# A change to a kernel

A Trainium2 kernel in raw Bass. Each change is traced through the code before it is run; then its result is given, and at the end why.

## The inputs

From the reference program:

~~~python
D_MODEL = 1024
BATCH = 1
SEQ = 256
DEPTH = 1
DEC_BATCH = 8
DEC_SEQ = 4
PAST_LEN = 1024
PAGE_SIZE = 128
ATTN_WIDTH = D_MODEL // 2
SSM_WIDTH = D_MODEL - ATTN_WIDTH
HEAD_DIM = 64
N_HEADS = ATTN_WIDTH // HEAD_DIM
DILATED_GROUPS = ((128, 1), (512, 4), (2048, 16))
MAX_WINDOW = max(w for w, _ in DILATED_GROUPS)
SSM_GROUP = 16
N_SSM_GROUPS = SSM_WIDTH // SSM_GROUP
SSM_STATE = 64
MIX_IN = 3 * ATTN_WIDTH + SSM_WIDTH
N_EXPERTS = 32
TOP_K = 4
D_FF = D_MODEL
SWIGLU_LIMIT = 7.0
SWIGLU_ALPHA = 1.702
MOE_BLOCK = 128
RMS_EPS = 1e-5
NEG_INF = -1e30
kernel_name = "hymba_dilated_s5_moe_step"
~~~

## The kernel

This version passes the check below. Parts that the changes do not touch are left out, as marked.

~~~python
from contextlib import ExitStack
import numpy as np
import concourse.bass as bass
from concourse import mybir
F32 = mybir.dt.float32
I32 = mybir.dt.int32
U32 = mybir.dt.uint32
ALU = mybir.AluOpType
ACT = mybir.ActivationFunctionType
AX = mybir.AxisListType.X
P = 128
D = 1024
J = D // P
SEQ, NB, NSEQ = 256, 8, 4
NS = NB * NSEQ
NTOK = SEQ + NS
TILES = [(0, P), (P, P), (SEQ, NS)]
# ... lines 18 to 21 left out
NEXP, TOPK, DFF = 32, 4, 1024
CAP = 32
NQ = D // (P // CAP)
CHUNKS = -(-NTOK // CAP)
NI = 16
HALF = SEQ // 2
EPS = 1e-5
ALPHA, LIMIT = 1.702, 7.0
# ... lines 30 to 37 left out
NPIECE = 12
NSLOT = 20
TURNS = 5
C_ID, C_GM, C_TRI, C_BP, C_BS, C_IOTA, C_QM = 0, 128, 256, 384, 768, 1600, 1984
C_STACK = 2048
C_TIE, C_PLACE, C_COL = 2080, 2112, 2144
C_ALL = 2146
APART = C_ALL - C_BP
FIXED = 2
# ... lines 47 to 51 left out
def constants():
# ... lines 53 to 63 left out
    for half in range(2):
        at = C_BS + 512 + 160 * half
        c[:, at:at + P] = window_bias(qpos - (16 * (r % 32) + r // 32)[None, :])
        s = np.arange(NS)[None, :]
        same = (half * 4 + p // 8 % 4) == s // NSEQ
        c[:, at + P:at + 160] = np.where(same, window_bias(qpos - (PAST + s % NSEQ)), NEG)
    c[:, C_IOTA:C_IOTA + 384] = np.arange(384)
    c[:, C_GM:C_GM + P] = (f // 16) % 2 == p // 64
    k = np.arange(NB * 8)[None, :]
    c[:, C_QM:C_QM + NB * 8] = (k % 8 // 2 == k // 8 % 4) & (k % 2 == p // 64)
    c[:, C_STACK:C_STACK + NEXP] = p % NEXP == np.arange(NEXP)
    e = np.arange(NEXP)
    tie = np.where(e < FIXED, 1e5 - e, NEXP - 1 - e)
    c[:, C_TIE:C_TIE + NEXP] = tie
    c[0:NEXP, C_COL], c[0:NEXP, C_COL + 1] = tie, e
    c[:, C_PLACE:C_PLACE + NEXP] = places()
    return c
def places():
    spread = sorted(range(NEXP - FIXED), key=lambda i: int(format(i + 1, "05b")[::-1], 2))
    rank = list(range(NEXP))
    for r, i in enumerate(spread):
        rank[FIXED + i] = FIXED + r
    return np.array(rank)
def decoder_step(nc, I, O):
    with ExitStack() as ctx:
# ... lines 89 to 108 left out
        ident = con[:, C_ID:C_ID + P]
# ... lines 110 to 113 left out
        stack = con[:, C_STACK:C_STACK + NEXP]
        x = sb("x", [P, 3, D])
        accT = sb("accT", [P, J, NTOK])
# ... lines 117 to 120 left out
        xn = uni[:, 0:3 * D].rearrange("p (t d) -> p t d", t=3)
# ... lines 122 to 124 left out
        def moe_buf(n):
            at[0] += n
            return uni[:, at[0] - n:at[0]]
        sel = moe_buf(3 * CAP).rearrange("p (t s) -> p t s", t=3)
        selg = moe_buf(3 * P).rearrange("p (t q s) -> p t q s", t=3, s=CAP)
        pick = moe_buf(CAP)
        xs = moe_buf(NQ)
# ... lines 132 to 138 stand in the diff
        b1_rows = uni[:, 6464:6464 + 512]
        e_tmp = tmp[:, 0:2048].rearrange("p (a i t) -> p a i t", a=2, i=NI)
        scb = uni[:, 4608:5376].rearrange("p (b n) -> p b n", b=2)
        prb = uni[:, 5376:6144].rearrange("p (b n) -> p b n", b=2)
        ptb = uni[:, 6144:6912].rearrange("p (b n) -> p b n", b=2)
# ... lines 144 to 151 left out
        b2_rows = kvr_flat[0:3 * NEXP, 2048:2048 + D]
        g_last = kvr_flat[:, 2048:2048 + D]
# ... lines 154 to 189 left out
        wr = low_buf(J * NEXP).rearrange("p (j e) -> p j e", j=J)
        vec = sb("vec", [P, 64])
        gmx, dsk, bgl, gat, gss = (vec[:, 0:8], vec[:, 8:12], vec[:, 12:16], vec[:, 16:20], vec[:, 20:24])
        bro = sb("bro", [P, NEXP])
        ones = sb("ones", [P, P])
# ... lines 195 to 198 left out
        lgT = uni[:, 4608:4608 + NTOK]
        kvb = kvg.rearrange("p (b t) -> p b t", b=4)
        st = sb("st", [P, 96])
        gT = sb("gT", [3 * NEXP, P])
        rt_s = routing[:, 0:576].rearrange("p (t k e) -> p t k e", t=3, k=6)
# ... lines 204 to 206 left out
        cnt = sb("cnt", [P, NEXP], I32)
        blk_n = sb("blk_n", [P, NEXP], I32)
        nblk = sb("nblk", [P, 2, NEXP])
        names_o = sb("names_o", [P, NEXP], I32)
        put = oh[0:NEXP, 0, :, :]
        rank = st[0:NEXP, 80:84]
        tie_row, place_row = con[0:NEXP, C_TIE:C_TIE + NEXP], con[0:NEXP, C_PLACE:C_PLACE + NEXP]
        tie_col, name_col = con[0:NEXP, C_COL:C_COL + 1], con[0:NEXP, C_COL + 1:C_COL + 2]
        ps = ctx.enter_context(nc.psum_tensor("ps", [P, 8, 512], F32))
        names = """x con prm win0 win1 wglu wout late gff kload0 kload1 vload0 vload1 vload2 vload3 out ss ms
# ... lines 217 to 226 stand in the diff
        def bc(ap, shape):
            return ap.broadcast_to(shape)
        def keys_to(n):
            rt = n % 5
            return kT4[:, :, P * rt:P * rt + P] if rt < 4 else kT1[:, :, 0:P]
        block = ctx.enter_context(nc.Block())
        def slot(turn, k):
            return slots[(NPIECE * turn + k) % NSLOT]
        def landed(turn, k):
            return s_w[(NPIECE * turn + k) % NSLOT]
# ... lines 237 to 246 left out
        def run_experts(eng, block_of, named=False):
            done = eng.alloc_register()
            eng.reg_mov(done, 0)
            def expert(turn, e, before):
                count = eng.value_load(cnt[0:1, bass.ds(e, 1)], min_val=1, max_val=NTOK)
                name = expert_at(eng, e) if named else None
                with eng.Fori(0, 2 * CAP, CAP) as p:
                    with eng.If(count > p):
                        with eng.Fori(p, 2 * p + CAP, CAP) as o:
                            with eng.If(count > 2 * o - p):
                                with eng.Fori(2 * o - p, 6 * o - 4 * p + CAP, CAP) as c:
                                    with eng.If(count > c):
                                        n = eng.snap(done, min_val=0, max_val=NEXP * CHUNKS)
                                        first = nc.s_assert_within(c, 0, CHUNKS * CAP - CAP, skip_runtime_bounds_check_because="p, o, c of the three loops give 0; 1, 2; 3 to 8 times CAP")
                                        block_of(n, turn, name, before, first)
                                        eng.reg_add(done, done, 1)
            with nc.Fori(0, NEXP // TURNS, engines=[eng.engine], hint_back_edge=eng is nc.tensor) as g:
                for turn in range(TURNS):
# ... lines 265 to 271 stand in the diff
            sp.dma_start(x[0:NS, 2, :], I["x_sample"].rearrange("b t d -> (b t) d")).then_inc(S["x"], 16)
            sp.dma_start(con[:, 0:2 * P], I["con"][:, 0:2 * P]).then_inc(S["con"], 16)
            def small(dst, src):
                sp.dma_start(dst, src).then_inc(S["prm"], 16)
            def late(dst, src):
                sp.dma_start(dst, src).then_inc(S["late"], 16)
            wv = I["w_in"][0].rearrange("(p j) (g n) -> p g j n", j=J, g=4)
            with nc.allow_non_contiguous_dma(reason="parameters of a few hundred words"):
                sp.dma_start(gmx, I["norm_mix_g"][0].rearrange("(p j) -> p j", j=J)).then_inc(S["gmx"], 16)
                small(ld[0:NI, 0:2], I["ssm_log_dt"][0].rearrange("(i g) -> i g", g=2))
# ... lines 282 to 296 left out
            sp.dma_start(con[:, 2 * P:], I["con"][:, 2 * P:]).then_inc(S["con_rest"], 16)
            for g in range(3):
                sp.dma_start(w_in[:, g, :, :], wv[:, g]).then_inc(S["win1"], 16)
            sp.dma_start(w_glu[:, :, :], I["w_glu"][0].rearrange("(j p) n -> p j n", p=P)).then_inc(S["wglu"], 16)
            sp.dma_start(wr[:, :, :], I["w_router"][0].rearrange("(p j) n -> p j n", j=J)).then_inc(S["wglu"], 16)
# ... lines 302 to 324 left out
            sp.dma_start(w_out, I["w_out"][0].rearrange("(j p) n -> p j n", p=P)).then_inc(S["wout"], 16)
# ... lines 326 to 332 left out
            for a, nm in enumerate("kv"):
                sp.dma_start(O[nm + "_p"].rearrange("a b (t p) h e -> p (a b t) (h e)", p=P), kv_rows[:, a, 0:2, :]).then_inc(S["out"], 16)
                sp.dma_start(O[nm + "_s"].rearrange("a b t h e -> (a b t) (h e)"), kv_rows[0:NS, a, 2, :]).then_inc(S["out"], 16)
            sp.wait_ge(S["sto"], 1)
            for r, nm in enumerate(("re_p", "im_p")):
                sp.dma_start(O[nm].rearrange("a b (i g) n -> (a b i) (g n)", g=2), st_out[0:NI, r, :]).then_inc(S["out"], 16)
            for r, nm in enumerate(("re_s", "im_s")):
                sp.dma_start(O[nm].rearrange("a b (i g) n -> (a b i) (g n)", g=2), st_out[:, 2 + r, :]).then_inc(S["out"], 16)
            sp.wait_ge(S["pv"], 2)
            sp.dma_start(g_row, I["norm_ffn_g"].broadcast_to([P, D])).then_inc(S["gff"], 16)
            def fill(n):
                turn, k = divmod(n, NPIECE)
                sp.dma_start(slots[n], piece(turn, k)).then_inc(landed(turn, k), 16)
# ... lines 346 to 349 left out
            for t in range(3):
                sp.dma_start(b2_rows[NEXP * t:NEXP * t + NEXP, :], I["b_moe2"][0]).then_inc(S["b2"], 16)
# ... lines 352 to 356 left out
            sp.wait_ge(S["wo_ps"], 3)
            for q in range(4):
                sp.dma_start(b1_rows[32 * q:32 * q + 32, :].rearrange("p (g n) -> p g n", g=2),
                             I["b_moe1"][0].rearrange("e (g q n) -> e q g n", g=2, q=4)[:, q]).then_inc(S["b2"], 16)
            for n in range(12, 18):
                fill(n)
            sp.wait_ge(S["lgT"], 1)
# ... lines 364 to 376 stand in the diff
            def blocks_ahead(e):
                return sp.value_load(blk_n[0:1, bass.ds(e, 1)], min_val=0, max_val=NEXP * CHUNKS)
            sp.wait_ge(S["blks"], 1)
            with sp.Fori(0, whole // TURNS) as g:
                for turn in range(TURNS):
                    e = g * TURNS + turn
                    ahead = blocks_ahead(e)
                    following = [expert_at(sp, e + 1), expert_at(sp, e + 2)]
                    for k in range(NPIECE):
                        refill(turn, following, k, ahead)
            for turn in range(whole % TURNS + 1):
                e = whole // TURNS * TURNS + turn
                ahead = blocks_ahead(e)
# ... lines 390 to 399 stand in the diff
            def link(ins):
                chain[0] += 1
                ins.then_inc(S["chain_p"], 1)
                pool.wait_ge(S["chain_p"], chain[0])
            tt = pool.tensor_tensor
            pool.memset(rt_s[:, :, :, :], 0.0)
# ... lines 406 to 471 left out
                pool.wait_ge(S["hhi"], i + 1)
                ins = pool.tensor_copy(hf[:, :, i:i + 1], ssm_h[:, b, :, SEQ - 1:SEQ])
            ins.then_inc(S["hfin"], 1)
            pool.wait_ge(S["glu_ps"], 4)
            pool.memset(h[:, 2, :], 0.0).then_inc(S["zero"], 1)
# ... lines 477 to 484 stand in the diff
            chain = [0]
            A = act.activation
            act.wait_ge(S["x"], 32)
            act.wait_ge(S["init"], 1)
            for t, (_, n) in enumerate(TILES):
                ins = A(xn[0:n, t, :], x[0:n, t, :], ACT.Square, accum_out=st[0:n, t:t + 1])
            ins.then_inc(S["ss"], 1)
            act.wait_ge(S["ms"], 1)
            A(st[:, 3:6], st[:, 3:6], ACT.Sqrt).then_inc(S["rt"], 1)
            def features_out(j):
                act.wait_ge(S["xT_ps"], j + 1)
                A(accT[:, j, :], ps[:, 4 + j % 4, 0:NTOK], ACT.Copy, scale=gmx[:, j:j + 1]).then_inc(S["xT_a"], 1)
# ... lines 497 to 508 left out
            for n, c in enumerate([12, 13, 14, 15] + list(range(12))):
                if n == 3:
                    act.wait_ge(S["bT_ps"], 1)
                    A(bT[:, :, :], ps[:, 0:2, :], ACT.Copy).then_inc(S["bT"], 1)
                act.wait_ge(S["proj"], n + 1)
                A(qkvu[:, c, :], ps[:, 4 + n % 2, 0:NTOK], ACT.Copy).then_inc(S["proj_ev"], 1)
                if n == 4:
                    act.wait_ge(S["bus_ps"], 1)
                    A(bus.rearrange("p (k n c) -> p n k c", k=4, n=4), ps[:, 0:4, 0:256].rearrange("p n (k c) -> p n k c", k=4), ACT.Copy).then_inc(S["bus"], 1)
            act.wait_ge(S["proj_ev"], 16)
            A(kT1[:, :, P:P + NS], qkvu[:, 4:8, SEQ:], ACT.Copy).then_inc(S["kown"], 1)
            for n in range(6):
                a, t = divmod(n, 3)
                rows = TILES[t][1]
                act.wait_ge(S["kvr_ps"], n + 1)
                A(kv_rows[0:rows, a, t, :], ps[0:rows, 4 + n % 2, :], ACT.Copy).then_inc(S["kvr"], 1)
            def key_tile(n):
# ... lines 526 to 528 left out
                A(keys_to(n), ps[:, 4 + n % 2, :].rearrange("p (c n) -> p c n", c=4), ACT.Copy).then_inc(S["ktA"], 1)
# ... lines 530 to 533 left out
            def sample_exp(half):
                act.wait_ge(S["nms"], half + 1)
                A(p_s[half], s_s, ACT.Exp, bias=st[:, 73:74], accum_out=st[:, 74:75]).then_inc(S["exs"], 1)
            def prompt_exp(hh):
# ... lines 538 to 540 left out
                A(prb[:, b, P:], scb[:, b, P:], ACT.Exp, bias=st[:, 13 + 2 * b:14 + 2 * b], accum_out=st[:, 17 + 2 * b:18 + 2 * b]).then_inc(S["ex"], 1)
            def prompt_out(hh):
                act.wait_ge(S["pt_ps"], hh + 1)
                A(ptb[:, hh % 2, :], ps[:, 6 + hh % 2, 0:3 * P], ACT.Copy).then_inc(S["pt"], 1)
            def probs_out(half):
# ... lines 546 to 548 left out
                A(p_T[0:NS, 640:768], ps[0:NS, 1, P:2 * P], ACT.Copy).then_inc(S["pts"], 1)
            def rows_of(half):
                act.wait_ge(S["pv"], half + 1)
                A(o_s[half], ps[:, 2, :], ACT.Copy).then_inc(S["o_ev"], 1)
# ... lines 553 to 580 left out
            A(st_out[:, 2:4, :], ps[:, 1, 2 * P:4 * P].rearrange("p (r n) -> p r n", r=2), ACT.Copy).then_inc(S["sto"], 1)
            for b in range(4):
                act.wait_ge(S["glu_ps"], b + 1)
                A(kvb[:, b, :], ps[:, 4 + b, 0:NTOK], ACT.Sigmoid, bias=bgl[:, b:b + 1]).then_inc(S["glu"], 1)
                if b == 0:
                    act.wait_ge(S["aTs"], 4)
                    A(sqa, aT[:, :, :], ACT.Square).then_inc(S["sqA"], 1)
            act.wait_ge(S["ms"], 2)
            A(st[:, 36:42], st[:, 36:42], ACT.Sqrt).then_inc(S["rt"], 1)
            def pairs(bank):
                return ps[:, bank, :].rearrange("p (a n) -> p a n", a=2)
            def early_out(jj):
                act.wait_ge(S["hT_ps"], jj + 1)
                A(accT[:, 2 * jj:2 * jj + 2, 0:P], pairs(jj)[:, :, 0:P], ACT.Copy)
                A(accT[:, 2 * jj:2 * jj + 2, SEQ:], pairs(jj)[:, :, P:P + NS], ACT.Copy).then_inc(S["xT_a"], 1)
            for k, t in enumerate(SERVED):
# ... lines 597 to 600 left out
                act.wait_ge(S["x2"], k + 1)
                b0 = 0 if t == 0 else 6
                A(ps[0:n, b0:b0 + 2, :], x[0:n, t, :].rearrange("p (a n) -> p a n", a=2), ACT.Square, accum_out=st[0:n, 48 + t:49 + t]).then_inc(S["ss3"], 1)
                act.wait_ge(S["ms3"], k + 1)
                A(st[:, 51 + t:52 + t], st[:, 51 + t:52 + t], ACT.Sqrt).then_inc(S["rt3"], 1)
            early_out(2)
            early_out(3)
            act.wait_ge(S["hT_ps"], 5)
            A(accT[:, 0:4, P:2 * P], ps[:, 4, :].rearrange("p (a n) -> p a n", a=4), ACT.Copy).then_inc(S["xT_a"], 1)
            act.wait_ge(S["hT_ps"], 6)
            act.wait_ge(S["hs3"], 1)
            for t, (_, n) in enumerate(TILES):
                ins = A(h[0:n, t, :], h[0:n, t, :], ACT.Copy, scale=st[0:n, 54 + t:55 + t])
            ins.then_inc(S["hs3"], 1)
# ... lines 615 to 635 stand in the diff
        @block.vector
        def _(dve):
            chain = [0]
            def link(ins):
                chain[0] += 1
                ins.then_inc(S["chain_v"], 1)
                dve.wait_ge(S["chain_v"], chain[0])
            tt, ts, stt = dve.tensor_tensor, dve.tensor_scalar, dve.scalar_tensor_tensor
            dve.memset(ones[:, :], 1.0)
            dve.memset(xb[:, :, :], 0.0)
            dve.memset(st[:, :], 1.0).then_inc(S["init"], 1)
            dve.wait_ge(S["ss"], 1)
            ts(st[:, 3:6], st[:, 0:3], 1.0 / D, EPS, ALU.mult, ALU.add).then_inc(S["ms"], 1)
# ... lines 649 to 659 left out
            def features_out(j):
                dve.wait_ge(S["xT_ps"], j + 1)
                ts(accT[:, j, :], ps[:, 4 + j % 4, 0:NTOK], gmx[:, j:j + 1], None, ALU.mult).then_inc(S["xT_d"], 1)
# ... lines 663 to 675 left out
            ts(two, two, PI_IN, -PI_IN, ALU.min, ALU.max).then_inc(S["red"], 1)
# ... lines 677 to 683 left out
            stt(cT[:, 1, :].rearrange("p (b n) -> p b n", b=4), ps[:, 3, :].rearrange("p (b n) -> p b n", b=4), -1.0, gm4, ALU.mult, ALU.mult).then_inc(S["xn"], 1)
# ... lines 685 to 709 left out
            for g in range(2):
                rows = slice(64 * g, 64 * g + 64)
# ... lines 712 to 794 left out
            def sample_normalise(half):
                dve.wait_ge(S["exs"], half + 1)
                link(dve.reciprocal(st[:, 75:76], st[:, 74:75]))
                ts(p_s[half], p_s[half], st[:, 75:76], None, ALU.mult).then_inc(S["pns"], 1)
# ... lines 799 to 843 left out
            for half in range(2):
                for g in range(2):
                    rows = slice(64 * g, 64 * g + 64)
                    dst = aT[rows, :, SEQ + 16 * half:SEQ + 16 * half + 16].rearrange("p c (b t) -> p c b t", t=NSEQ)
                    dve.tensor_copy(dst, sel_o[rows, half, :, :, g, :]).then_inc(S["aTs"], 1)
            dve.wait_ge(S["sqA"], 1)
            dve.wait_ge(S["aTs"], 4)
            tt(aT[:, :, :], aT[:, :, :], bc(gat.unsqueeze(2), [P, 4, NTOK]), ALU.mult).then_inc(S["mixa"], 1)
            dve.tensor_reduce(sums[:, 0, :], sqa.rearrange("p b t -> p t b"), AX, ALU.add)
            for b in range(4):
                dve.wait_ge(S["glu"], b + 1)
                link(tt(sqs[:, b, :], yS[:, b, :], kvb[:, b, :], ALU.mult))
                stt(kvb[:, b, :], yS[:, b, :], gss[:, b:b + 1], kvb[:, b, :], ALU.mult, ALU.mult).then_inc(S["mix"], 1)
            link(tt(sqs, sqs, sqs, ALU.mult))
            dve.tensor_reduce(sums[:, 1, :], sqs.rearrange("p b t -> p t b"), AX, ALU.add).then_inc(S["sq"], 1)
            dve.wait_ge(S["ssq"], 1)
            for t, (_, n) in enumerate(TILES):
                ins = ts(st[0:n, 36 + 2 * t:38 + 2 * t], ps[0:n, 5, 2 * t:2 * t + 2], 1.0 / 512, EPS, ALU.mult, ALU.add)
            ins.then_inc(S["ms"], 1)
            dve.wait_ge(S["rt"], 2)
            link(dve.reciprocal(st[:, 42:48], st[:, 36:42]))
            for k, t in enumerate(SERVED):
                n = TILES[t][1]
                dve.wait_ge(S["wo_ps"], k + 1)
                if t == 2:
# ... lines 869 to 875 left out
                    ins.then_inc(S["x2"], 1)
                else:
                    b0 = 4 * t
                    xv = x[0:n, t, :].rearrange("p (a n) -> p a n", a=2)
                    link(stt(xv, ps[0:n, b0:b0 + 2, :], st[0:n, 42 + 2 * t:43 + 2 * t], xv, ALU.mult, ALU.add))
                    stt(xv, ps[0:n, b0 + 2:b0 + 4, :], st[0:n, 43 + 2 * t:44 + 2 * t], xv, ALU.mult, ALU.add).then_inc(S["x2"], 1)
                if k == 0:
                    dve.wait_ge(S["gff"], 16)
                    dve.wait_ge(S["zero"], 2)
                dve.wait_ge(S["x2"], k + 1)
                tt(h[0:n, t, :], x[0:n, t, :], g_row[0:n, :], ALU.mult).then_inc(S["h"], 1)
                dve.wait_ge(S["ss3"], k + 1)
                ts(st[:, 51 + t:52 + t], st[:, 48 + t:49 + t], 1.0 / D, EPS, ALU.mult, ALU.add).then_inc(S["ms3"], 1)
                dve.wait_ge(S["rt3"], k + 1)
                ins = dve.reciprocal(st[:, 54 + t:55 + t], st[:, 51 + t:52 + t])
            ins.then_inc(S["hs3"], 1)
            dve.wait_ge(S["hs3"], 1)
# ... lines 893 to 904 stand in the diff
            link(ins)
            for t, (_, n) in enumerate(TILES):
                ins = dve.max_index(tidx[0:n, t, :], top[0:n, t, 0:8], lg[0:n, t, :])
            link(ins)
            link(dve.tensor_copy(top[:, :, 16:20], tidx[:, :, 0:4]))
            tt(es, lg, bc(top[:, :, 0:1], [P, 3, NEXP]), ALU.subtract).then_inc(S["rout"], 1)
            o1 = oh
            link(tt(o1, bc(iota[:, 0:NEXP].unsqueeze(1).unsqueeze(1), [P, 3, TOPK, NEXP]), bc(top[:, :, 16:20].unsqueeze(3), [P, 3, TOPK, NEXP]), ALU.is_equal))
            dve.tensor_reduce(masks, o1.rearrange("p t k e -> p t e k"), AX, ALU.add).then_inc(S["mask"], 1)
            dve.wait_ge(S["mask"], 1)
            dve.wait_ge(S["gex"], 1)
            link(tt(es, es, masks, ALU.mult))
            link(dve.tensor_reduce(top[:, :, 24:25], es, AX, ALU.add))
            link(dve.reciprocal(top[:, :, 25:26], top[:, :, 24:25]))
            tt(es, es, bc(top[:, :, 25:26], [P, 3, NEXP]), ALU.mult).then_inc(S["gates"], 1)
            dve.wait_ge(S["gates"], 1)
            def by_expert(table, u, n):
                return table[0:n, :, u].rearrange("p e t -> p t e")
# ... lines 923 to 996 stand in the diff
            pe.wait_ge(S["con"], 16)
            pe.wait_ge(S["xn"], 1)
            def features(j):
                if j >= 4:
                    pe.wait_ge(S["xT_a"] if j % 2 else S["xT_d"], j // 2 - 1)
                for t, (t0, n) in enumerate(TILES):
                    ins = tp(ps[:, 4 + j % 4, t0:t0 + n], xn[0:n, t, j::J], ident[0:n, 0:n])
# ... lines 1004 to 1043 left out
            def bu(i):
                rows = slice(32 * (i % 4), 32 * (i % 4) + 32)
# ... lines 1046 to 1051 left out
            def bu_samples():
                for i in range(NI):
                    rows, blk = slice(32 * (i % 4), 32 * (i % 4) + 32), i // 4
# ... lines 1055 to 1070 left out
            def kv_tokens(n):
                a, t = divmod(n, 3)
                t0, rows = TILES[t]
# ... lines 1074 to 1097 left out
            def scores(b):
# ... lines 1099 to 1107 left out
                for hp in range(4):
                    ins = mm(ps[32 * hp:32 * hp + 32, 1, 0:P + NS], qz[:, hp, b, :], kT1[:, hp, :], start=(b % 4 == 0), stop=(b % 4 == 3),
                             skip_group_check=True)
# ... lines 1111 to 1151 left out
            def prompt_scores(hh):
                b, hp, rows = hh % 2, hh // 2, slice(64 * (hh % 2), 64 * (hh % 2) + 64)
# ... lines 1154 to 1163 left out
            def prompt_values(hh):
                b, hp, rows = hh % 2, hh // 2, slice(64 * (hh % 2), 64 * (hh % 2) + 64)
# ... lines 1166 to 1234 left out
            ins.then_inc(S["wo_ps"], 1)
            def mixed_rows(t, a):
                t0, src = TILES[t][0], (aT, kvb)[a]
# ... lines 1238 to 1249 left out
            ins.then_inc(S["ssq"], 1)
            mixed_rows(0, 1).then_inc(S["wo_ps"], 1)
            pe.wait_ge(S["x2"], 1)
            pe.wait_ge(S["ms"], 2)
            pe.wait_ge(S["ss3"], 1)
            pe.wait_ge(S["glu"], 4)
            mixed_rows(1, 0)
            mixed_rows(1, 1).then_inc(S["wo_ps"], 1)
            pe.wait_ge(S["h"], 2)
            pe.wait_ge(S["ss3"], 2)
            for j in range(J):
                at = 256 * (j % 2)
                tp(ps[:, j // 2, at:at + P], h[:, 0, j::J], ident)
                ins = tp(ps[:, j // 2, at + P:at + P + NS], h[0:NS, 2, j::J], ident[0:NS, 0:NS])
                if j % 2:
                    ins.then_inc(S["hT_ps"], 1)
            pe.wait_ge(S["h"], 3)
            for j in range(J):
                ins = tp(ps[:, 4 + j // 4, P * (j % 4):P * (j % 4) + P], h[:, 1, j::J], ident)
                if j % 4 == 3:
                    ins.then_inc(S["hT_ps"], 1)
            pe.wait_ge(S["xT_a"], 4 + 5)
            pe.wait_ge(S["xT_d"], 4 + 1)
# ... lines 1273 to 1324 stand in the diff
                        ins = mm(hidden(q), xe[:, k % 2, quarter(k // 2)], slot(turn, k)[:, :, NQ * q:NQ * q + NQ], start=False, stop=(k == 7),
                                 skip_group_check=True)
                    return ins
# ... lines 1328 to 1353 stand in the diff
                    if k == 7:
# ... lines 1355 to 1372 stand in the diff
                    ins = second_product(k)
                    if k == NPIECE - 1:
# ... lines 1375 to 1389 stand in the diff
_OUTS = [("y_p", (1, SEQ, D)), ("y_s", (NB, NSEQ, D)), ("k_p", (1, 1, SEQ, H, HD)), ("v_p", (1, 1, SEQ, H, HD)),
         ("re_p", (1, 1, 32, 64)), ("im_p", (1, 1, 32, 64)), ("k_s", (1, NB, NSEQ, H, HD)), ("v_s", (1, NB, NSEQ, H, HD)),
         ("re_s", (1, NB, 32, 64)), ("im_s", (1, NB, 32, 64))]
def kernel(**inputs):
    import numpy as _np
# ... lines 1395 to 1398 left out
    arrays, ins, outs = {}, {}, {}
# ... lines 1400 to 1402 left out
        ins[name] = nc.dram_tensor(f"in_{name}_dram", a.shape, _mybir.dt.from_np(a.dtype), kind="ExternalInput").ap()
# ... lines 1404 to 1408 left out
~~~

## The check

Each version is built for the chip and then run in the instruction-level simulator with its race detector on. The run must end, and the outputs must be finite and agree with the reference within bounds. A version can fail by a data race, a semaphore race, a deadlock, NaN or inf, wrong values, a read of memory that it has not written, or a refusal by the build. The simulator fills memory that was never written with NaN and refuses most reads of bytes that still belong to an earlier tile.

## Change 1, to the kernel above

~~~diff
--- before.py
+++ after.py
@@ -132,7 +132,9 @@
         xe = moe_buf(NQ).rearrange("p (m c) -> p m c", c=P)
         glu_b, sig, lin, mid = (moe_buf(NQ) for _ in range(4))
         mt = moe_buf(NQ).rearrange("p (m c) -> p m c", c=P)
-        y = moe_buf(512)
+        y = moe_buf(NQ)
+        g_quarter = moe_buf(NQ)
+        y_quarter = xs
         selT = moe_buf(3 * P)
         posm = moe_buf(NEXP * 3).rearrange("p (e t) -> p e t", e=NEXP)
         gate = moe_buf(NEXP * 3).rearrange("p (e t) -> p e t", e=NEXP)
@@ -217,10 +219,10 @@
             rt xn dt prmT exps red xT_ps xT_d xT_a proj proj_ev bT_ps bT bu bu_used bus_ps
             hlo g1 hhi yps bus hs ysps yS_ready kvr_ps kvr qbd s_ps nm ex pn pt_ps pt o_ps aT kt_ps ktA ktD kown
             nms exs pns pts_ps pts pv aTs sto_ps sto hfin gel1 gel2 gg glu_ps glu sq sqA ssq mix mixa zero mask lgT lgs
-            wo_ps x2 ss3 ms3 rt3 hs3 h hT_ps lg rout gates posps cntr gT_ps gT b2ps chain_v chain_p
+            wo_ps x2 ss3 ms3 rt3 hs3 h hT_ps lg rout gates posps cntr gT_ps gT chain_v chain_p
             gex ysv b2 etab_p etab_v gmx con_rest sc osel o_ev yfin
-            sel selg pick gath xs xeT_ps xe hid glin sgm swc midr selT_ps selT mt_ps mt out_ps y comb acc
-            w_used w_last init blks""".split()
+            sel selg pick gath xs xeT_ps xe hid glin sgm swc midr selT_ps selT mt_ps mt out_ps y comb
+            w_used init blks""".split()
         S = {n: sem("s_" + n) for n in names}
         s_w = [sem(f"s_w{k}") for k in range(NSLOT)]
         NPRM = 11
@@ -265,7 +267,7 @@
                     expert(turn, g * TURNS + turn, g * (16 * TURNS * NPIECE // NSLOT))
             for turn in range(NEXP % TURNS):
                 expert(turn, NEXP // TURNS * TURNS + turn, 16 * (NEXP // TURNS * TURNS * NPIECE // NSLOT))
-            return eng.snap(done, min_val=0, max_val=NEXP * CHUNKS)
+            return eng.snap(done, min_val=NEXP, max_val=NEXP * CHUNKS)
         @block.sync
         def _(sp):
             sp.dma_start(x[:, 0:2, :], I["x_prompt"][0].rearrange("(t p) d -> p t d", p=P)).then_inc(S["x"], 16)
@@ -364,13 +366,16 @@
             fill(18)
             sp.wait_ge(S["cntr"], 1)
             fill(19)
-            sp.wait_ge(S["comb"], 2)
-            sp.dma_start(g_last, I["norm_final_g"].rearrange("(a d) -> a d", a=1).broadcast_to([P, D])).then_inc(S["gff"], 16)
+            sp.wait_ge(S["comb"], 3)
+            g_final = I["norm_final_g"].rearrange("(a d) -> a d", a=1)
+            sp.dma_start(g_last, g_final.broadcast_to([P, D])).then_inc(S["gff"], 16)
+            for q in range(4):
+                sp.dma_start(g_quarter[32 * q:32 * q + 32, :], g_final[:, NQ * q:NQ * q + NQ].broadcast_to([NS, NQ])).then_inc(S["gff"], 16)
             def refill(turn, following, k, ahead):
                 if k < NPIECE - 1:
                     sp.wait_ge(S["w_used"], ahead * (NPIECE - 1) + (k + 1))
                 else:
-                    sp.wait_ge(S["w_last"], ahead + 1)
+                    sp.wait_ge(S["out_ps"], ahead + 1)
                 later, k2 = divmod(k + NSLOT, NPIECE)
                 sp.dma_start(slot(turn, k), piece(following[later - 1], k2)).then_inc(landed(turn, k), 16)
             whole, rest = divmod(NEXP * NPIECE - NSLOT, NPIECE)
@@ -390,10 +395,13 @@
                 following = [expert_at(sp, e + d) for d in (1, 2) if e + d < NEXP]
                 for k in range(NPIECE if turn < whole % TURNS else rest):
                     refill(turn, following, k, ahead)
+            for t in range(2):
+                sp.wait_ge(S["yfin"], t + 1)
+                sp.dma_start(O["y_p"][0, P * t:P * t + P, :], x[:, t, :]).then_inc(S["out"], 16)
             sp.wait_ge(S["yfin"], 3)
-            sp.dma_start(O["y_p"][0].rearrange("(t p) d -> p t d", p=P), x[:, 0:2, :]).then_inc(S["out"], 16)
-            sp.dma_start(O["y_s"].rearrange("b t d -> (b t) d"), x[0:NS, 2, :]).then_inc(S["out"], 16)
-            sp.wait_ge(S["out"], 16 * 10)
+            for q in range(4):
+                sp.dma_start(O["y_s"].rearrange("b t d -> (b t) d")[:, NQ * q:NQ * q + NQ], y_quarter[32 * q:32 * q + 32, :]).then_inc(S["out"], 16)
+            sp.wait_ge(S["out"], 16 * 14)
         @block.gpsimd
         def _(pool):
             chain = [0]
@@ -477,8 +485,9 @@
             pool.wait_ge(S["ssq"], 1)
             pool.memset(y, 0.0).then_inc(S["y"], 1)
             pool.memset(selT, 0.0).then_inc(S["selT"], 1)
+            pool.memset(selg, 0.0).then_inc(S["selg"], 1)
             pool.memset(posm, -1.0)
-            pool.memset(gate, 0.0)
+            pool.memset(gate, 0.0).then_inc(S["swc"], 1)
             pool.memset(xs, 0.0).then_inc(S["zero"], 1)
         @block.scalar
         def _(act):
@@ -615,21 +624,22 @@
             act.wait_ge(S["rout"], 1)
             A(rt_s[:, :, 2, :], rt_s[:, :, 2, :], ACT.Exp).then_inc(S["gex"], 1)
             act.wait_ge(S["gT_ps"], 1)
-            A(gT[0:2 * NEXP, :], ps[0:2 * NEXP, 4, 0:P], ACT.Copy)
-            A(gT[2 * NEXP:, 0:NS], ps[2 * NEXP:3 * NEXP, 4, 0:NS], ACT.Copy).then_inc(S["gT"], 1)
+            A(gT[0:2 * NEXP, :], ps[0:2 * NEXP, 6, 0:P], ACT.Copy)
+            A(gT[2 * NEXP:, 0:NS], ps[2 * NEXP:3 * NEXP, 6, 0:NS], ACT.Copy).then_inc(S["gT"], 1)
             def act_pass(n, turn, e, before, first):
                 act.wait_ge(S["glin"], n + 1)
                 A(sig, glu_b, ACT.Sigmoid, scale=ALPHA).then_inc(S["sgm"], 1)
                 act.wait_ge(S["selT_ps"], n + 1)
-                A(selT[:, 0:NTOK], ps[:, 5, 0:NTOK], ACT.Copy).then_inc(S["selT"], 1)
+                A(selT, ps[:, 5, 0:3 * P], ACT.Copy).then_inc(S["selT"], 1)
                 act.wait_ge(S["out_ps"], n + 1)
-                A(y[:, 0:256], ps[:, 4, 0:256], ACT.Copy).then_inc(S["w_last"], 1)
-                A(y[:, 256:512], ps[:, 4, 256:512], ACT.Copy).then_inc(S["y"], 1)
+                A(y, ps[:, 7, 0:NQ], ACT.Copy).then_inc(S["y"], 1)
             act.wait_ge(S["cntr"], 1)
             total = run_experts(act, act_pass)
-            for t, (_, n) in enumerate(TILES):
-                act.wait_ge(S["acc"], total * 3 + (t + 4))
-                ins = A(h[0:n, t, :], x[0:n, t, :], ACT.Square, accum_out=st[0:n, 60 + t:61 + t])
+            act.wait_ge(S["comb"], 3 + 1)
+            A(sig, ps[:, 4, 0:NQ], ACT.Square, accum_out=st[:, 62:63]).then_inc(S["ss"], 1)
+            for t in range(2):
+                act.wait_ge(S["comb"], 3 + 2 + t)
+                ins = A(h[:, t, :].rearrange("p (q n) -> p q n", q=4), ps[:, 0:4, NQ * t:NQ * t + NQ], ACT.Square, accum_out=st[:, 60 + t:61 + t])
             ins.then_inc(S["ss"], 1)
             act.wait_ge(S["ms"], 3)
             A(st[:, 63:66], st[:, 63:66], ACT.Sqrt).then_inc(S["rt"], 1)
@@ -893,12 +903,12 @@
             dve.wait_ge(S["hT_ps"], 6)
             dve.tensor_copy(accT[:, 4:8, P:2 * P], ps[:, 5, :].rearrange("p (a n) -> p a n", a=4)).then_inc(S["xT_d"], 1)
             dve.wait_ge(S["lgT"], 1)
-            dve.tensor_copy(lgT, ps[:, 2, 0:NTOK]).then_inc(S["lgs"], 1)
+            dve.tensor_copy(lgT, ps[:, 5, 0:NTOK]).then_inc(S["lgs"], 1)
             dve.wait_ge(S["zero"], 3)
             dve.wait_ge(S["lg"], 1)
             lg, masks, es = rt_s[:, :, 0, :], rt_s[:, :, 1, :], rt_s[:, :, 2, :]
             for t, (_, n) in enumerate(TILES):
-                ins = stt(lg[0:n, t, :], ps[0:n, 0, 32 * t:32 * t + 32], st[0:n, 54 + t:55 + t], bro[0:n, :], ALU.mult, ALU.add)
+                ins = stt(lg[0:n, t, :], ps[0:n, 6, 32 * t:32 * t + 32], st[0:n, 54 + t:55 + t], bro[0:n, :], ALU.mult, ALU.add)
             link(ins)
             for t, (_, n) in enumerate(TILES):
                 ins = dve.max(top[0:n, t, 0:8], lg[0:n, t, :])
@@ -923,74 +933,77 @@
             for u, n in ((slice(0, 2), P), (slice(2, 3), NS)):
                 dve.tensor_copy(by_expert(gate, u, n), es[0:n, u, :])
             dve.wait_ge(S["posps"], 1)
-            link(stt(rt_s[:, :, 3, :], ps[:, 1, 0:96].rearrange("p (t e) -> p t e", t=3), 1.0, masks, ALU.add, ALU.mult))
+            link(stt(rt_s[:, :, 3, :], ps[:, 7, 0:96].rearrange("p (t e) -> p t e", t=3), 1.0, masks, ALU.add, ALU.mult))
             for u, n in ((slice(0, 2), P), (slice(2, 3), NS)):
                 ts(by_expert(posm, u, n), rt_s[0:n, u, 3, :], -1.0, None, ALU.add)
-            stt(put[:, 0, :], ps[0:NEXP, 1, 96:128], float(NEXP), tie_row, ALU.mult, ALU.add)
-            link(stt(rank[:, 0:1], ps[0:NEXP, 1, 128:129], float(NEXP), tie_col, ALU.mult, ALU.add))
+            stt(put[:, 0, :], ps[0:NEXP, 7, 96:128], float(NEXP), tie_row, ALU.mult, ALU.add)
+            link(stt(rank[:, 0:1], ps[0:NEXP, 7, 128:129], float(NEXP), tie_col, ALU.mult, ALU.add))
             link(ts(put[:, 1, :], put[:, 0, :], rank[:, 0:1], None, ALU.is_gt))
             link(dve.tensor_reduce(rank[:, 1:2], put[:, 1, :], AX, ALU.add))
             link(ts(put[:, 1, :], place_row, rank[:, 1:2], None, ALU.is_equal))
             ts(put[:, 2, :], put[:, 1, :], name_col, None, ALU.mult)
-            ts(put[:, 3, :], put[:, 1, :], ps[0:NEXP, 1, 128:129], None, ALU.mult).then_inc(S["gates"], 1)
+            ts(put[:, 3, :], put[:, 1, :], ps[0:NEXP, 7, 128:129], None, ALU.mult).then_inc(S["gates"], 1)
             dve.wait_ge(S["gT_ps"], 2)
-            dve.tensor_copy(names_o[:, :], ps[:, 1, 192:224])
-            ts(cnt[:, :], ps[:, 1, 224:256], 1.0, None, ALU.max).then_inc(S["cntr"], 1)
-            link(ts(nblk[:, 0, :], ps[:, 1, 224:256], 1.0, (CAP - 1) / 2, ALU.max, ALU.add))
+            dve.tensor_copy(names_o[:, :], ps[:, 7, 192:224])
+            ts(cnt[:, :], ps[:, 7, 224:256], 1.0, None, ALU.max).then_inc(S["cntr"], 1)
+            link(ts(nblk[:, 0, :], ps[:, 7, 224:256], 1.0, (CAP - 1) / 2, ALU.max, ALU.add))
             link(ts(nblk[:, 0, :], nblk[:, 0, :], 1.0 / CAP, ROUND, ALU.mult, ALU.add))
             link(ts(nblk[:, 0, :], nblk[:, 0, :], -ROUND, None, ALU.add))
             link(dve.tensor_tensor_scan(nblk[:, 1, :], ones[:, 0:NEXP], nblk[:, 0, :], 0.0, ALU.mult, ALU.add))
             ts(blk_n[:, :], nblk[:, 1, :], -1.0, None, ALU.add).then_inc(S["blks"], 1)
-            def rows(t):
-                return x[0:TILES[t][1], t, :].rearrange("p (a n) -> p a n", a=2)
-            dve.wait_ge(S["b2ps"], 1)
-            tt(rows(0), rows(0), ps[:, 4:6, :], ALU.add).then_inc(S["acc"], 1)
-            def add_back(count, t):
-                dve.wait_ge(S["comb"], count)
-                b0 = 0 if t == 2 else 6
-                tt(rows(t), rows(t), ps[0:TILES[t][1], b0:b0 + 2, :], ALU.add).then_inc(S["acc"], 1)
+            for table in (gate, posm):
+                for q in range(1, 4):
+                    ins = dve.tensor_copy(table[32 * q:32 * q + 32, :, 2], table[0:NS, :, 2])
+            link(ins)
+            def gating(n):
+                dve.wait_ge(S["hid"], n)
+                ts(glu_b, ps[:, 5, 0:NQ], LIMIT, None, ALU.min).then_inc(S["glin"], 1)
+                ts(lin, ps[:, 5, NQ:2 * NQ], LIMIT, -LIMIT, ALU.min, ALU.max).then_inc(S["swc"], 1)
+                dve.wait_ge(S["glin"], n)
+                dve.wait_ge(S["swc"], n * 2)
+                stt(lin, lin, 1.0, glu_b, ALU.add, ALU.mult).then_inc(S["swc"], 1)
+                dve.wait_ge(S["swc"], n * 2 + 1)
+                dve.wait_ge(S["sgm"], n)
+                tt(mid, lin, sig, ALU.mult).then_inc(S["midr"], 1)
+                dve.wait_ge(S["mt_ps"], n)
+                dve.tensor_copy(mt, ps[:, 7, 0:NQ].rearrange("p (m c) -> p m c", c=P)).then_inc(S["mt"], 1)
             def dve_pass(n, turn, e, before, first):
                 ib = bc(iota[:, bass.ds(first, CAP)].unsqueeze(1), [P, 3, CAP])
                 pb = bc(posm[:, bass.ds(e, 1), :].rearrange("p e t -> p (e t)").unsqueeze(2), [P, 3, CAP])
+                dve.wait_ge(S["selg"], n + 1)
                 tt(sel, ib, pb, ALU.is_equal).then_inc(S["sel"], 1)
+                with dve.If(n > 0):
+                    gating(n)
                 dve.tensor_copy(pick, bc(stack[:, bass.ds(e, 1)], [P, CAP])).then_inc(S["pick"], 1)
-                add_back(n * 3 + 1, 1)
-                add_back(n * 3 + 2, 2)
                 dve.wait_ge(S["gath"], n + 1)
-                dve.tensor_copy(xs, ps[:, 2, 0:NQ]).then_inc(S["xs"], 1)
+                dve.tensor_copy(xs, ps[:, 6, 0:NQ]).then_inc(S["xs"], 1)
+                dve.wait_ge(S["xeT_ps"], n + 1)
+                dve.tensor_copy(xe, ps[:, 6, NQ:2 * NQ].rearrange("p (m c) -> p m c", c=P)).then_inc(S["xe"], 1)
                 dve.wait_ge(S["sel"], n + 1)
                 gb = bc(gate[:, bass.ds(e, 1), :].rearrange("p e t -> p (e t)").unsqueeze(2), [P, 3, CAP])
                 for q in range(P // CAP):
-                    ins = tt(selg[:, :, q, :], sel, gb, ALU.mult)
+                    rows = slice(CAP * q, CAP * q + CAP)
+                    tt(selg[:, 0:2, q, :], sel[:, 0:2, :], gb[:, 0:2, :], ALU.mult)
+                    ins = tt(selg[rows, 2, q, :], sel[rows, 2, :], gb[rows, 2, :], ALU.mult)
                 ins.then_inc(S["selg"], 1)
-                dve.wait_ge(S["xeT_ps"], n + 1)
-                dve.tensor_copy(xe, ps[:, 3, 0:NQ].rearrange("p (m c) -> p m c", c=P)).then_inc(S["xe"], 1)
-                add_back(n * 3 + 3, 0)
-                dve.wait_ge(S["hid"], n + 1)
-                ts(glu_b, ps[:, 2, 0:NQ], LIMIT, None, ALU.min).then_inc(S["glin"], 1)
-                ts(lin, ps[:, 2, NQ:2 * NQ], LIMIT, -LIMIT, ALU.min, ALU.max).then_inc(S["swc"], 1)
-                dve.wait_ge(S["glin"], n + 1)
-                dve.wait_ge(S["swc"], n * 2 + 1)
-                stt(lin, lin, 1.0, glu_b, ALU.add, ALU.mult).then_inc(S["swc"], 1)
-                dve.wait_ge(S["swc"], n * 2 + 2)
-                dve.wait_ge(S["sgm"], n + 1)
-                tt(mid, lin, sig, ALU.mult).then_inc(S["midr"], 1)
-                dve.wait_ge(S["mt_ps"], n + 1)
-                dve.tensor_copy(mt, ps[:, 3, 0:NQ].rearrange("p (m c) -> p m c", c=P)).then_inc(S["mt"], 1)
             dve.wait_ge(S["cntr"], 1)
             total = run_experts(dve, dve_pass, named=True)
-            add_back(total * 3 + 1, 1)
-            add_back(total * 3 + 2, 2)
-            for t in range(3):
-                add_back(total * 3 + (3 + t), t)
-            dve.wait_ge(S["ss"], 2)
-            ts(st[:, 63:66], st[:, 60:63], 1.0 / D, EPS, ALU.mult, ALU.add).then_inc(S["ms"], 1)
+            dve.memset(st[:, 90:91], 0.0).then_inc(S["sel"], 1)
+            gating(total)
+            dve.memset(st[:, 91:92], 0.0).then_inc(S["pick"], 1)
+            dve.memset(st[:, 92:93], 0.0).then_inc(S["xs"], 1)
+            dve.wait_ge(S["ss"], 3)
+            ts(st[:, 63:65], st[:, 60:62], 1.0 / D, EPS, ALU.mult, ALU.add)
+            dve.wait_ge(S["ssq"], 2)
+            ts(st[:, 65:66], ps[:, 5, 0:1], 1.0 / D, EPS, ALU.mult, ALU.add).then_inc(S["ms"], 1)
             dve.wait_ge(S["rt"], 3)
-            dve.wait_ge(S["gff"], 32)
+            dve.wait_ge(S["gff"], 16 * 6)
             dve.reciprocal(st[:, 66:69], st[:, 63:66]).then_inc(S["ms"], 1)
             dve.wait_ge(S["ms"], 4)
-            for t, (_, n) in enumerate(TILES):
-                stt(x[0:n, t, :], x[0:n, t, :], st[0:n, 66 + t:67 + t], g_last[0:n, :], ALU.mult, ALU.mult).then_inc(S["yfin"], 1)
+            for t in range(2):
+                by_quarter = lambda rows: rows.rearrange("p (q n) -> p q n", q=4)
+                stt(by_quarter(x[:, t, :]), ps[:, 0:4, NQ * t:NQ * t + NQ], st[:, 66 + t:67 + t], by_quarter(g_last), ALU.mult, ALU.mult).then_inc(S["yfin"], 1)
+            stt(y_quarter, ps[:, 4, 0:NQ], st[:, 68:69], g_quarter, ALU.mult, ALU.mult).then_inc(S["yfin"], 1)
         @block.tensor
         def _(pe):
             mm, tp = pe.matmul, pe.transpose
@@ -1273,52 +1286,78 @@
             for k in range(2):
                 for q in range(4):
                     j = 4 * k + q
-                    ins = mm(ps[32 * q:32 * q + 32, 2, 0:NTOK], wr[:, j, :], accT[:, j, :], start=(k == 0), stop=(k == 1), skip_group_check=True)
+                    ins = mm(ps[32 * q:32 * q + 32, 5, 0:NTOK], wr[:, j, :], accT[:, j, :], start=(k == 0), stop=(k == 1), skip_group_check=True)
             ins.then_inc(S["lgT"], 1)
             pe.wait_ge(S["lgs"], 1)
             for t, (t0, n) in enumerate(TILES):
-                ins = mm(ps[0:n, 0, 32 * t:32 * t + 32], lgT[:, t0:t0 + n], stack, start=True, stop=True)
+                ins = mm(ps[0:n, 6, 32 * t:32 * t + 32], lgT[:, t0:t0 + n], stack, start=True, stop=True)
             ins.then_inc(S["lg"], 1)
+            def residual(t):
+                for q in range(4):
+                    if t < 2:
+                        mm(ps[:, q, NQ * t:NQ * t + NQ], ident, x[:, t, NQ * q:NQ * q + NQ], start=True, stop=True, skip_group_check=True)
+                    else:
+                        mm(ps[32 * q:32 * q + 32, 4, 0:NQ], ident[0:NS, 0:NS], x[0:NS, 2, NQ * q:NQ * q + NQ], start=True, stop=True, skip_group_check=True)
+            residual(0)
+            residual(2)
             pe.wait_ge(S["mask"], 1)
             for t, (t0, n) in enumerate(TILES):
                 for u in range(t + 1):
                     m = TILES[u][1]
                     w = tri[0:m, 0:n] if u == t else ones[0:m, 0:n]
-                    mm(ps[0:n, 1, 32 * t:32 * t + 32], w, rt_s[0:m, u, 1, :], start=(u == 0), stop=(u == t))
+                    mm(ps[0:n, 7, 32 * t:32 * t + 32], w, rt_s[0:m, u, 1, :], start=(u == 0), stop=(u == t))
             for u in range(3):
                 m = TILES[u][1]
-                ins = mm(ps[:, 1, 96:128], ones[0:m, :], rt_s[0:m, u, 1, :], start=(u == 0), stop=(u == 2))
+                ins = mm(ps[:, 7, 96:128], ones[0:m, :], rt_s[0:m, u, 1, :], start=(u == 0), stop=(u == 2))
             for u in range(3):
                 m = TILES[u][1]
-                ins = mm(ps[0:NEXP, 1, 128:129], rt_s[0:m, u, 1, :], ones[0:m, 0:1], start=(u == 0), stop=(u == 2))
+                ins = mm(ps[0:NEXP, 7, 128:129], rt_s[0:m, u, 1, :], ones[0:m, 0:1], start=(u == 0), stop=(u == 2))
             ins.then_inc(S["posps"], 1)
+            residual(1)
             pe.wait_ge(S["gates"], 1)
             for t, (t0, n) in enumerate(TILES):
-                ins = mm(ps[NEXP * t:NEXP * t + NEXP, 4, 0:n], rt_s[0:n, t, 2, :], ident[0:n, 0:n], start=True, stop=True)
+                ins = mm(ps[NEXP * t:NEXP * t + NEXP, 6, 0:n], rt_s[0:n, t, 2, :], ident[0:n, 0:n], start=True, stop=True)
             ins.then_inc(S["gT_ps"], 1)
             pe.wait_ge(S["gates"], 2)
-            mm(ps[:, 1, 192:256], ones[0:NEXP, :], put[:, 2:4, :], start=True, stop=True).then_inc(S["gT_ps"], 1)
+            mm(ps[:, 7, 192:256], ones[0:NEXP, :], put[:, 2:4, :], start=True, stop=True).then_inc(S["gT_ps"], 1)
             pe.wait_ge(S["gT"], 1)
             pe.wait_ge(S["b2"], 16 * 7)
-            pe.wait_ge(S["blks"], 1)
-            for c in range(2):
-                for t, b0 in ((0, 4), (1, 6), (2, 0)):
-                    e0, n = NEXP * t, TILES[t][1]
-                    ins = mm(ps[0:n, b0 + c, :], gT[e0:e0 + NEXP, 0:n], b2_rows[e0:e0 + NEXP, 512 * c:512 * c + 512], start=True, stop=True)
-                    if c == 1:
-                        ins.then_inc(S["comb" if t else "b2ps"], 1)
+            for t in (0, 2, 1):
+                e0, n = NEXP * t, TILES[t][1]
+                if t == 1:
+                    pe.wait_ge(S["comb"], 2)
+                for q in range(4):
+                    out = ps[:, q, NQ * t:NQ * t + NQ] if t < 2 else ps[32 * q:32 * q + 32, 4, 0:NQ]
+                    ins = mm(out, gT[e0:e0 + NEXP, 0:n], b2_rows[e0:e0 + NEXP, NQ * q:NQ * q + NQ], start=False, stop=True, skip_group_check=True)
+                ins.then_inc(S["comb"], 1)
             pe.wait_ge(S["cntr"], 1)
             def quarter(q):
                 return slice(CAP * q, CAP * q + CAP)
             def sum_back(t):
-                b0 = 0 if t == 2 else 6
-                for c in range(2):
-                    rows = slice(64 * c, 64 * c + 64)
-                    ins = mm(ps[:, b0 + c, :], selT[rows, P * t:P * t + P], y[rows, :], start=True, stop=True)
-                ins.then_inc(S["comb"], 1)
+                if t == 2:
+                    return mm(ps[:, 4, 0:NQ], selT[:, 2 * P:], y, start=False, stop=True, skip_group_check=True)
+                for q in range(4):
+                    ins = mm(ps[:, q, NQ * t:NQ * t + NQ], selT[quarter(q), P * t:P * t + P], y[quarter(q), :], start=False, stop=True, skip_group_check=True)
+                return ins
+            def hidden(q):
+                return ps[quarter(q), 5, :].rearrange("p (g n) -> p g n", g=2)
+            def gather(n):
+                pe.wait_ge(S["sel"], n + 1)
+                for t in range(3):
+                    for q in range(4):
+                        ins = mm(ps[quarter(q), 6, 0:NQ], sel[:, t, :], h[:, t, NQ * q:NQ * q + NQ], start=(t == 0), stop=(t == 2), skip_group_check=True)
+                ins.then_inc(S["gath"], 1)
+            def gathered_columns(n):
+                pe.wait_ge(S["pick"], n + 1)
+                pe.wait_ge(S["selT"], n + 1)
+                pe.wait_ge(S["xs"], n + 1)
+                for m in range(2):
+                    ins = tp(ps[:, 6, NQ + P * m:NQ + P * m + P], xs[:, m::2], ident)
+                ins.then_inc(S["xeT_ps"], 1)
+            def first_bias():
+                for q in range(4):
+                    mm(hidden(q), pick[quarter(q), :], b1_rows[quarter(q), :].rearrange("p (g n) -> p g n", g=2), start=True, stop=False, skip_group_check=True)
             def pe_pass(n, turn, e, before, first):
-                def hidden(q):
-                    return ps[quarter(q), 2, :].rearrange("p (g n) -> p g n", g=2)
                 def first_product(k):
                     pe.wait_ge(landed(turn, k), before + loads(turn, k))
                     for q in range(4):
@@ -1328,26 +1367,10 @@
                 def second_product(k):
                     pe.wait_ge(landed(turn, k), before + loads(turn, k))
                     for m in range(2):
-                        for c in range(2):
-                            ins = mm(ps[quarter(2 * c + m), 4, :], mt[:, m, quarter(k - 8)], slot(turn, k)[:, m, 512 * c:512 * c + 512], start=(k == 8), stop=(k == 11),
-                                     skip_group_check=True)
+                        for q in range(4):
+                            ins = mm(ps[quarter(q), 7, 0:NQ], mt[:, m, quarter(k - 8)], slot(turn, k)[:, m, NQ * q:NQ * q + NQ],
+                                     start=(k == 8 and m == 0), stop=(k == 11 and m == 1), skip_group_check=True)
                     return ins
-                pe.wait_ge(S["sel"], n + 1)
-                for t in range(3):
-                    for q in range(4):
-                        ins = mm(ps[quarter(q), 2, 0:NQ], sel[:, t, :], h[:, t, NQ * q:NQ * q + NQ], start=(t == 0), stop=(t == 2), skip_group_check=True)
-                ins.then_inc(S["gath"], 1)
-                pe.wait_ge(S["y"], n + 1)
-                pe.wait_ge(S["selT"], n + 1)
-                pe.wait_ge(S["acc"], n * 3 + 2)
-                sum_back(0)
-                pe.wait_ge(S["pick"], n + 1)
-                pe.wait_ge(S["xs"], n + 1)
-                for m in range(2):
-                    ins = tp(ps[:, 3, P * m:P * m + P], xs[:, m::2], ident)
-                ins.then_inc(S["xeT_ps"], 1)
-                for q in range(4):
-                    mm(hidden(q), pick[quarter(q), :], b1_rows[quarter(q), :].rearrange("p (g n) -> p g n", g=2), start=True, stop=False, skip_group_check=True)
                 pe.wait_ge(S["xe"], n + 1)
                 for k in range(8):
                     ins = first_product(k)
@@ -1355,18 +1378,18 @@
                         ins.then_inc(S["hid"], 1)
                     else:
                         ins.then_inc(S["w_used"], 1)
-                pe.wait_ge(S["acc"], n * 3 + 4)
-                sum_back(1)
-                sum_back(2)
+                pe.wait_ge(S["y"], n + 1)
+                sum_back(0)
+                sum_back(1).then_inc(S["w_used"], 1)
+                gather(n + 1)
                 pe.wait_ge(S["midr"], n + 1)
                 for m in range(2):
-                    ins = tp(ps[:, 3, P * m:P * m + P], mid[:, m::2], ident)
+                    ins = tp(ps[:, 7, P * m:P * m + P], mid[:, m::2], ident)
                 ins.then_inc(S["mt_ps"], 1)
-                pe.wait_ge(S["selg"], n + 1)
+                sum_back(2)
+                pe.wait_ge(S["selg"], n + 2)
                 for t in range(3):
                     ins = tp(ps[:, 5, P * t:P * t + P], selg[:, t, :, :].rearrange("p q s -> p (q s)"), ident)
-                    if t == 0:
-                        ins.then_inc(S["w_used"], 1)
                 ins.then_inc(S["selT_ps"], 1)
                 pe.wait_ge(S["mt"], n + 1)
                 for k in range(8, NPIECE):
@@ -1375,15 +1398,22 @@
                         ins.then_inc(S["out_ps"], 1)
                     else:
                         ins.then_inc(S["w_used"], 1)
+                gathered_columns(n + 1)
+                first_bias()
             pe.wait_ge(S["hs3"], 2)
+            gather(0)
+            gathered_columns(0)
+            first_bias()
             total = run_experts(pe, pe_pass)
             pe.wait_ge(S["y"], total + 1)
             pe.wait_ge(S["selT"], total + 1)
-            pe.wait_ge(S["acc"], total * 3 + 2)
-            sum_back(0)
-            pe.wait_ge(S["acc"], total * 3 + 4)
-            sum_back(1)
-            sum_back(2)
+            sum_back(2).then_inc(S["comb"], 1)
+            sum_back(0).then_inc(S["comb"], 1)
+            sum_back(1).then_inc(S["comb"], 1)
+            pe.wait_ge(S["ss"], 2)
+            for q in range(4):
+                ins = mm(ps[quarter(q), 5, 0:1], stack, st[:, 62:63], start=True, stop=True)
+            ins.then_inc(S["ssq"], 1)
 _INS = """x_prompt x_sample cache_k cache_v state_ssm_re state_ssm_im norm_mix_g w_in attn_out_norm_g
     ssm_a_re ssm_a_im ssm_log_dt ssm_b_re ssm_b_im ssm_c_re ssm_c_im ssm_d w_glu b_glu ssm_out_norm_g
     w_out norm_ffn_g w_router b_router w_moe1 b_moe1 w_moe2 b_moe2 norm_final_g""".split()
~~~

### Trace

1. Hunks in order.
- Buffers: `y` shrinks to NQ = 1024 // 4 = 256; `g_quarter` is new; `y_quarter` aliases `xs`.
- Names: `b2ps`, `acc`, `w_last` go; `min_val` of the total becomes 32.
- SP: the `g_last` load waits `comb` 3; four `g_quarter` loads; the last piece waits `out_ps`; split stores, `out` 16 * 14.
- Pool: `selg` zeroed (+1 `selg`); the `gate` memset increments `swc`.
- ACT: `gT` from bank 6; `selT` 384 wide from bank 5; `y` from bank 7; final squares read banks 4 and 0 to 3.
- DVE: routing moves to banks 5, 6, 7; sample rows of `gate` and `posm` copied to three more quadrants; `gating` delayed one block; final scale read from PSUM.
- PE: `residual` seeds banks 0 to 4; bias and `sum_back` accumulate there; `gather`, `gathered_columns`, `first_bias` run one block ahead; a new sum into bank 5.

2. Counts. `out`: 4 + 2 + 2 + 2 + 4 = 14 DMAs, matching 16 * 14. `gff`: 1 + 1 + 4 = 6, matching 16 * 6. `w_used` per block: 7 from k = 0..6, 1 on `sum_back(1)`, 3 from k = 8..10, total 11 = NPIECE - 1. `swc`: 1 from Pool, then gating(1) brings 2 and 3, matching `n * 2` and `n * 2 + 1`. `comb`: 3 from the bias loop, then 4, 5, 6 from the tail. These agree.

3. Does `residual` keep both tiles in banks 0 to 3? `residual(0)` writes `ps[:, q, 0:256]` with `start=True`. `residual(1)` later writes `ps[:, q, 256:512]`, also with `start=True`, on all 128 partitions of the same bank q. The Trainium skill, PSUM — Partial Sum Buffer, states that a first matmul clears the written-bits of the whole 2 KiB bank on the quadrants it writes, leaves the data, and that a later matmul without the flag overwrites where the bit is clear. After `residual(1)`, columns 256:512 have their bits set and columns 0:256 have them clear.

4. The next PE write to those columns is the bias loop, `for t in (0, 2, 1)`: for t = 0, `mm(out, gT[...], b2_rows[...], start=False, ...)` with `out = ps[:, q, 0:256]`. Matmuls complete in program order, and the order is `residual(0)`, `residual(2)`, routing sums in bank 7, `residual(1)`, writes to banks 6 and 7, then this one. Nothing writes columns 0:256 of banks 0 to 3 in between. So it overwrites: the x rows of tile 0 are replaced by the gated bias. Tile 1 adds correctly. Tile 2 in bank 4 starts once per quadrant, so it adds too. The first 128 rows of `y_p` lose the residual, finite but wrong, on every schedule.

5. Could a bank conflict come earlier? Before the loop: bank 5 is overwritten by the logits after `xT_d` 4 + 1, which follows the DVE copy of `ps[:, 5, :]`. `residual(0)` and `residual(2)` come after `xT_a` 4 + 5, which closes the ACT reads of banks 0 to 4. Bank 6: DVE reads the logits before `mask`, and PE writes the gate transposes after `gates` 1; ACT reads them, and `gather(0)` follows `gT` 1. Bank 7: DVE reads before `gates` 2, PE writes 192:256 after it; the `nblk` read is linked ahead of sel(0), which `gather(0)` waits for. The row-tile writes of the bias loop are split by `comb` 2 for tiles 0 and 1. Closed by those waits.

6. Bank 5 in the loop, block 0. Order on PE: `first_bias`, first product (`hid` 1), the `selg` transposes, then `first_bias` again. DVE reads the hidden values in gating(1) and signals `midr` 1; PE waits `midr` 1 before the transposes. ACT copies `selT` and raises it to 2; `gathered_columns(1)` waits `selT` 2 before `first_bias`. On the last block T - 1 the wait is `selT` T + 1, the last ACT copy. Ordered.

7. Bank 7. The `mid` transposes of block n follow `pe.wait_ge(S["y"], n + 1)`, which is ACT's copy for block n - 1. DVE copies `mt`, and the second product waits `mt` n + 1. With `start=(k == 8 and m == 0)` each quadrant starts once. ACT rewrites `y` after `out_ps` n + 1, which is attached to a matmul later than all three `sum_back` calls. ACT rewrites `selT` after `selT_ps`, also later than `sum_back(2)`.

8. Bank 6. `gather(n + 1)` waits `sel` n + 2; DVE issues that after `selg` n + 2, which completes behind its `xs` and `xe` copies of pass n on the in-order queue. The transposes wait `xs`, and the `xe` copy waits `xeT_ps`. In the tail, the memset that raises `sel` has no `selg` wait in front of it; it follows those copies in the DVE queue only, which is the weakest ordering found and at most a possible finding late in the run.

9. Deadlock? DVE pass 0 gives sel 1, pick 1, xs 1, xe 1, selg 2. PE block 0 needs xe 1, y 1 (Pool), sel 2. DVE pass 1 gives sel 2, then gating(1) waits `hid` 1 and `mt_ps` 1; PE reaches `mt_ps` after `midr` 1. `selg` 2 is already there. `gathered_columns(1)` needs pick 2 and xs 2, which follow gating(1) and `gath` 2. The tail memsets supply sel, pick and xs T + 1. SP's refill waits `out_ps` ahead + 1, produced for every block. No cycle.

10. SBUF overwrites. `sel` for pass n + 1 is written after `xs` waited `gath` n + 1. `selg` in pass n + 1 is written after `xeT_ps` n + 2, later than the transposes of block n. `pick` n + 1 follows gating, after `hid`. `xe` follows `xeT_ps` n + 2, after the first product. `g_last` overwrites `b2_rows` after `comb` 3. `x` is rewritten after `ms` 4, long after `residual`. `y_quarter` is written after `ssq` 2, behind the last transposes of `xs`.

11. First reads. `selg[:, 2, ...]` is zero off the diagonal from the Pool memset, waited at `selg` 1. The buffer total changes by -256 + 256 = 0 words, so the offset of `b1_rows` is not reached newly. `g_quarter` is covered on 128 partitions by four loads; some of its previous users are in lines left out. The quadrant copies have one SBUF input, and the `selg` products start both inputs on the same partition. Final reads of banks 0 to 4 by ACT finish at `ss` 3 before DVE reads them.

12. Weighing. The semaphore counts agree and no cycle appears. The lost residual of step 4 is certain on every schedule and arises before the expert loop, since the simulator follows the written-bits; it shows either as a report there or at the comparison. The tail ordering of step 8 is only possible. The forecast is finite outputs with `y_p` rows 0 to 127 wrong.

Verdict before the run: it gives wrong values (chance of passing: 5 in 100).

### Result

The version failed with a data race.

~~~text
PsumBankConflict: PSUM bank conflict (core 0): Activation READ(ps) and the earlier PE WRITE(ps) both use PSUM bank 0, partitions 0-31, and nothing orders them: the earlier instruction is PE instruction #5743 and engine Activation is only synchronized with PE instructions through #5742.
Prior Instruction I-6490 :  PE Matmult out=[dt.float32@ps_set+256:[[4096, 128], [1, 256]]] in=[dt.float32@uni_set+5376:[[9440, 32], [1, 256]], dt.float32@uni_set+6016:[[9440, 32], [1, 128]]] start_tensor_calc=False stop_tensor_calc=True tile_size=(32, 128) tile_position=(0, 0) 
Current Instruction I-2081 : ACT Activation wait:S[s_comb]>=5 out=[dt.float32@uni_set:[[9440, 128], [1, 1024]], dt.float32@st_set+60:[[96, 128], [1, 1]]] in=[dt.float32@ps_set:[[4096, 128], [512, 4], [1, 256]], 0, 1, 0] func=ActivationFunctionType.Square 
~~~

## Trying a fix

The message sets ACT's Square, I-2081, which waits `s_comb` >= 5 and reads columns 0:256 of banks 0 to 3, against PE's I-6490 (PE #5743), which writes `ps_set+256`: bank 0, columns 256:512. That is `sum_back(1)`, q = 0. The tail of change 1 raises `comb` to 4, 5 and 6 for tiles 2, 0 and 1, so `3 + 2 + t` at t = 0 covers PE only through #5742, the end of `sum_back(0)`. The columns differ but the bank is shared. A repair must hold both Squares until `comb` 6, where the reader stands. Bank 4 may keep `comb` 4. The other fault is step 4's: `residual(1)` clears tile 0's written-bits, so each bank needs one start for both tiles.

~~~diff
--- before.py
+++ after.py
@@ -639,5 +639,5 @@
             A(sig, ps[:, 4, 0:NQ], ACT.Square, accum_out=st[:, 62:63]).then_inc(S["ss"], 1)
             for t in range(2):
-                act.wait_ge(S["comb"], 3 + 2 + t)
+                act.wait_ge(S["comb"], 3 + 3)
                 ins = A(h[:, t, :].rearrange("p (q n) -> p q n", q=4), ps[:, 0:4, NQ * t:NQ * t + NQ], ACT.Square, accum_out=st[:, 60 + t:61 + t])
             ins.then_inc(S["ss"], 1)
@@ -1293,12 +1293,8 @@
                 ins = mm(ps[0:n, 6, 32 * t:32 * t + 32], lgT[:, t0:t0 + n], stack, start=True, stop=True)
             ins.then_inc(S["lg"], 1)
-            def residual(t):
-                for q in range(4):
-                    if t < 2:
-                        mm(ps[:, q, NQ * t:NQ * t + NQ], ident, x[:, t, NQ * q:NQ * q + NQ], start=True, stop=True, skip_group_check=True)
-                    else:
-                        mm(ps[32 * q:32 * q + 32, 4, 0:NQ], ident[0:NS, 0:NS], x[0:NS, 2, NQ * q:NQ * q + NQ], start=True, stop=True, skip_group_check=True)
-            residual(0)
-            residual(2)
+            for q in range(4):
+                mm(ps[:, q, :].rearrange("p (t n) -> p t n", t=2), ident, x[:, 0:2, NQ * q:NQ * q + NQ], start=True, stop=True, skip_group_check=True)
+            for q in range(4):
+                mm(ps[32 * q:32 * q + 32, 4, 0:NQ], ident[0:NS, 0:NS], x[0:NS, 2, NQ * q:NQ * q + NQ], start=True, stop=True, skip_group_check=True)
             pe.wait_ge(S["mask"], 1)
             for t, (t0, n) in enumerate(TILES):
@@ -1314,5 +1310,4 @@
                 ins = mm(ps[0:NEXP, 7, 128:129], rt_s[0:m, u, 1, :], ones[0:m, 0:1], start=(u == 0), stop=(u == 2))
             ins.then_inc(S["posps"], 1)
-            residual(1)
             pe.wait_ge(S["gates"], 1)
             for t, (t0, n) in enumerate(TILES):
~~~

With `comb` 6 every PE write to banks 0 to 3 has completed before ACT reads them, and DVE follows at `ss` 3. One 512-column matmul per bank seeds both prompt tiles and leaves all their written-bits set, so bias and expert sums add. Its x tile 1 is ready, since `h` 3 was waited, and `xT_a` 9 frees the banks. No count changes. The remaining risk is a later fault in the tail or the stores that the stopped run hid. Chance of passing: 85 in 100.

The patched version passed the check.

The run confirms that the patched version passes; it was not run on a chip. Waiting for `comb` 6 cures the bank conflict, giving up the overlap of tile 0's square with `sum_back(1)`. Making PE wait for that square before `sum_back(1)` would be another place to mend, so "must" in the text before the run is too strong; the second Square had waited `comb` 6 already. The merged seed keeps the residual in PSUM but moves tile 1's seeding ahead of the routing sums; no run tested it alone, so step 4's fault is not proven.

## Why change 1 failed

The deciding rule comes from the Trainium skill, PSUM — Partial Sum Buffer: two engines in one bank and quadrant collide even on disjoint columns, raising an error and mostly returning wrong data to the reader. By that rule the ACT square of tile 0 could read wrong data on the chip whenever the two overlap (not run). Before the change ACT squared `x` in SBUF, behind `acc`, and read no PSUM there.

The trace in hindsight. The trace did not test the final ACT reads against the tail of PE. Step 2 counted "`comb`: 3 from the bias loop, then 4, 5, 6 from the tail. These agree." and took matching counts for safety. Step 11 checked only "Final reads of banks 0 to 4 by ACT finish at `ss` 3 before DVE reads them", the ACT and DVE pair. Step 3 had already set down that tiles 0 and 1 share banks 0 to 3; laying `3 + 2 + t` = 5 beside the still pending `sum_back(1)` would have shown the conflict.

Steps 3 and 4 hold by the written-bit rule, though the failing version never reached the comparison. Step 12 forecast finite wrong outputs, so its verdict missed the bank conflict, which ended the run before any comparison. Step 8 was also wrong to call the tail's `sel` memset ordered by the DVE queue only: the last `gather(n + 1)` stands on PE behind its own wait for `xe` n + 1, so DVE's `xs` and `xe` reads of bank 6 are already covered.

To carry over. When a change packs two tiles into different columns of the same PSUM banks, check each read against every access by another engine to that bank and quadrant, not only to its own columns: each must be ordered before the read or after it. A read between two writes is ordered against both when it waits for the earlier write and the later write waits for it. A fault that shows only as finite wrong outputs ranks below a race met later in the run, since it surfaces only at the comparison.
